# A change to a kernel

A Trainium2 kernel in Tile. Each change is traced through the code before it is run; then its result is given, and at the end why.

## The inputs

From the reference program:

~~~python
D_MODEL = 1024
BATCH = 1
SEQ = 512
DEPTH = 2
GRID_W = 64
CTX_LEN = 256
N_MIXERS = 2
N_POOL_GROUPS = 4
POOL_WINDOWS = (2, 4, 8, 16)
POOL_GROUP_DIM = D_MODEL // N_POOL_GROUPS
HEAD_DIM = 128
N_Q_HEADS = D_MODEL // HEAD_DIM
N_KV_HEADS = 2
Q_PER_KV = N_Q_HEADS // N_KV_HEADS
QKV_DIM = (N_Q_HEADS + 2 * N_KV_HEADS) * HEAD_DIM
ROPE_THETA = 10000.0
Q_BLOCK = 128
D_FF = 4 * D_MODEL
N_MOD = 6
EPS = 1e-6
N_POOL_LAYERS = (DEPTH + 1) // 2
N_ATTN_LAYERS = DEPTH // 2
kernel_name = 'hybrid_pool_attn_dit_block'
_drawn_inputs = setup_inputs
def setup_inputs(seed: int = 0) -> dict:
    key = jax.random.key(seed)
    ks = jax.random.split(key, 20)
    f32 = jnp.float32
    nrm = lambda k, shape: jax.random.normal(k, shape, f32)
    gain = lambda k, shape: 1.0 + 0.05 * nrm(k, shape)
    return {
        'x': nrm(ks[0], (BATCH, SEQ, D_MODEL)),
        'c': nrm(ks[1], (BATCH, D_MODEL)),
        'ctx': nrm(ks[2], (BATCH, CTX_LEN, D_MODEL)),
        'c_ctx': nrm(ks[3], (D_MODEL,)),
        'w_ada': nrm(ks[4], (DEPTH, D_MODEL, N_MOD * D_MODEL)) * (0.5 * D_MODEL ** -0.5),
        'b_ada': 0.01 * nrm(ks[5], (DEPTH, N_MOD * D_MODEL)),
        'g_mix_pre': gain(ks[6], (DEPTH, D_MODEL)),
        'g_mix_post': gain(ks[7], (DEPTH, D_MODEL)),
        'g_mlp_pre': gain(ks[8], (DEPTH, D_MODEL)),
        'g_mlp_post': gain(ks[9], (DEPTH, D_MODEL)),
        'w_pool': nrm(ks[10], (N_POOL_LAYERS, N_POOL_GROUPS, POOL_GROUP_DIM, POOL_GROUP_DIM)) * POOL_GROUP_DIM ** -0.5,
        'pool_scale': 1.0 + 0.1 * nrm(ks[11], (N_POOL_LAYERS, D_MODEL)),
        'w_qkv': nrm(ks[12], (N_ATTN_LAYERS, D_MODEL, QKV_DIM)) * D_MODEL ** -0.5,
        'g_q': gain(ks[13], (N_ATTN_LAYERS, HEAD_DIM)),
        'g_k': gain(ks[14], (N_ATTN_LAYERS, HEAD_DIM)),
        'w_o': nrm(ks[15], (N_ATTN_LAYERS, D_MODEL, D_MODEL)) * D_MODEL ** -0.5,
        'w_mlp_in': nrm(ks[16], (DEPTH, D_MODEL, D_FF)) * D_MODEL ** -0.5,
        'w_mlp_out': nrm(ks[17], (DEPTH, D_FF, D_MODEL)) * D_FF ** -0.5,
    }
def setup_inputs(seed=0):
    import zlib
    import numpy as np
    out = dict(_drawn_inputs(seed))
    spreads = {}
    factors = {'g_mix_pre': 3.306, 'g_mix_post': 2.891, 'g_mlp_post': 2.846, 'g_q': 8.0, 'g_k': 8.0}
    for name, (base, spread) in spreads.items():
        noise = np.random.default_rng([zlib.crc32(name.encode()), seed]).standard_normal(out[name].shape)
        drawn = base * np.exp(spread * noise) if base else spread * noise
        out[name] = __import__('jax').numpy.asarray(drawn.astype(out[name].dtype))
    for name, factor in factors.items():
        out[name] = (out[name] * factor).astype(out[name].dtype)
    return out
~~~

## The kernel

This version passes the check below. Parts that the changes do not touch are left out, as marked.

~~~python
from contextlib import ExitStack
import numpy as np
import concourse.bass as bass
from concourse import mybir
from concourse._compat import with_exitstack
from concourse.masks import make_identity
F32 = mybir.dt.float32
F32R = mybir.dt.float32r
BF16 = mybir.dt.bfloat16
AF = mybir.ActivationFunctionType
ALU = mybir.AluOpType
AX = mybir.AxisListType
PSUM = bass.MemoryType.PSUM
P = 128
D = 1024
KT = D // P
LAT = 512
CTX = 256
TOK = LAT + CTX
NL = LAT // P
NT = TOK // P
# ... lines 22 to 27 left out
HALO = 8
BW = P + 2 * HALO
SEGS = ((0, LAT), (LAT, CTX))
SH1, SC1, GT1, SH2, SC2, GT2 = range(6)
TC_OPTS = dict(schedule_with_timeline_sim=True)
class Steps:
    def __init__(self):
        self.items = []
    def at(self, t, fn, *args):
        self.items.append((t, len(self.items), fn, args))
    def run(self):
        for _, _, fn, args in sorted(self.items, key=lambda z: z[:2]):
            fn(*args)
@with_exitstack
def backbone(ctx: ExitStack, tc, x, c, ctx_in, c_ctx, w_ada, b_ada, g_mix_pre, g_mix_post,
             g_mlp_pre, g_mlp_post, w_pool, pool_scale, w_qkv, g_q, g_k, w_o, w_mlp_in,
             w_mlp_out, rope, band, out):
    nc = tc.nc
    sy, ve, sc, gp, te = nc.sync, nc.vector, nc.scalar, nc.gpsimd, nc.tensor
    const = ctx.enter_context(tc.tile_pool(name="const", bufs=1))
# ... lines 48 to 52 left out
    def residents(stack):
        pool = stack.enter_context(tc.tile_pool(name="residents", bufs=1, side="right"))
        return (pool.tile([P, NT, D], F32, name="xr"), pool.tile([P, 2, D], F32, name="gate"),
                pool.tile([P, D], BF16, name="junk"))
    xr, gate, junk = residents(held[0])
    psA = ctx.enter_context(tc.tile_pool(name="psA", bufs=2, space=PSUM))
    psB = ctx.enter_context(tc.tile_pool(name="psB", bufs=4, space=PSUM))
    spill = ctx.enter_context(tc.tile_pool(name="spill", bufs=1, space=bass.MemoryType.DRAM)).tile([P, NT, D], F32, name="spill")
    acc = const.tile([P, NT * D], F32, name="acc")
# ... lines 62 to 64 left out
    cond = const.tile([P, KT, 32], F32, name="cond")
    sel = const.tile([P, 32], F32, name="sel")
    mods = [const.tile([P, 48, 2], F32, name=f"mods{i}") for i in range(2)]
    avec = [[const.tile([P, KT, 2], F32, name=f"avec{i}{s}") for s in range(2)] for i in range(2)]
    nhalf = const.tile([P, 4], F32, name="nhalf")
    grow = const.tile([P, 2, HD], F32, name="grow")
    ra = const.tile([P, 2 * KT * TOK], F32R, name="ra")
# ... lines 72 to 77 left out
    def open_units():
# ... lines 79 to 81 left out
        unit.extend(units[:, 4096 * i: 4096 * (i + 1)] for i in range(2))
    hH = ra[:, 0:KT * TOK].rearrange("p (k n) -> p k n", n=TOK)
    hL = ra[:, KT * TOK:].rearrange("p (k n) -> p k n", n=TOK)
    accv = acc.rearrange("p (t n) -> p t n", n=D)
    def raw_load(src, width, pool=None):
        t = (pool or pools[0]).tile([P, 2048], F32, tag="raw", name="raw")
        d = sy.dma_start(t.rearrange("p (a b) -> p a b", b=width), src)
        if pinned[0]:
            tc.keep_in_program_order(d)
        return t
    def work_tile():
        return tmp.tile([P, D], F32, tag="t", name="work")
    def sm_tile(tag):
        return small.tile([P, 8], F32, tag=tag, name=tag, bufs=2 if tag == "gc" else 8)
    def split_halves(raw, hi, lo):
        for q in range(2):
            z = slice(1024 * q, 1024 * q + 1024)
            sc.copy(hi[:, z], raw[:, z])
            ve.tensor_tensor(out=lo[:, z], in0=raw[:, z], in1=hi[:, z], op=ALU.subtract)
    def split(raw, hi, lo, pin=False, pool_hi=False, pool_lo=False, q=None):
        if q is not None:
            raw, hi, lo = (z[:, 512 * q:512 * q + 512] for z in (raw, hi, lo))
        a = gp.tensor_copy(hi, raw) if pool_hi else sc.copy(hi, raw)
        if pin:
            tc.keep_in_program_order(a)
        b = (gp if pool_lo else ve).tensor_tensor(out=lo, in0=raw, in1=hi, op=ALU.subtract)
        if pin:
            tc.keep_in_program_order(b)
    HALVES, THIRDS = ((0, 512), (512, 512)), ((0, 512), (512, 256), (768, 256))
    class Ring:
        def __init__(self, slots, halves=False):
            self.slots, self.n, self.halves = slots, 0, halves
        def load(self, src, width, pin=False, wait=None):
            raw = raw_load(src, width, rawp)
# ... lines 116 to 120 left out
            elif wait is None:
                split(raw, hi, lo, pin)
            else:
                wait.append((raw, hi, lo))
            f = lambda a: a.rearrange("p (k n) -> p k n", n=width)
            return f(hi), f(lo)
    def mean_square(src, ss, n):
        sc.activation(junk[:, 0:src.shape[-1]], src, AF.Square, scale=float(D) ** -0.5, accum_out=ss[:, n:n + 1])
        sc.activation(ss[:, n + 4:n + 5], ss[:, n:n + 1], AF.Identity, bias=ss[:, n + 3:n + 4] if n else eps)
    def rstd(ss, parts):
        r = sm_tile("rs")
        gp.tensor_tensor(out=r[:, 0:1], in0=ss[:, parts + 3:parts + 4], in1=nhalf[:, 0:1], op=ALU.pow)
        return r
    def row_rstd(src):
        ss = sm_tile("ss")
        mean_square(src, ss, 0)
        return rstd(ss, 1)
    make_identity(nc, ident)
    onesr = const.tile([P, 2], F32R, name="onesr")
    ve.memset(nhalf, -0.5)
# ... lines 141 to 146 stand in the diff
    row = lambda a: a.rearrange("l (r p) -> (l r) p", p=P)
    xt = x.rearrange("b (t p) d -> p (b t) d", p=P)
    ct = ctx_in.rearrange("b (t p) d -> p (b t) d", p=P)
    xload = lambda t: sy.dma_start(xr[:, t, :], xt[:, t, :] if t < NL else ct[:, t - NL, :])
# ... lines 151 to 166 stand in the diff
    pp = psB.tile([P, 512], F32, tag="b", name="pp")
    te.transpose(pp[:, 128:256], pr2, ident)
    te.transpose(pp[:, 0:128], pr1, ident)
    ve.tensor_reduce(out=sel, in_=ident.rearrange("p (j c) -> p c j", c=32), axis=AX.X, op=ALU.add)
    sc.activation(cond[:, :, 0:2].rearrange("p k c -> p c k"),
                  pp[:, 160:176].rearrange("p (c k) -> p c k", k=KT), AF.Silu)
    ve.tensor_copy(cols, pp[:, 0:128])
    ve.tensor_copy(gpc, pp[:, 128:160])
    parts, seeded, stale = {}, {}, [0]
    adaps = {}
    def ada_mm(i, m, c0, width, u):
        nk = 2048 // width
# ... lines 179 to 202 stand in the diff
                         in1=cols[:, i * 48 + at: i * 48 + at + w].unsqueeze(2).broadcast_to([P, w, nc_]),
                         op=ALU.add)
        if m in (SC1, SC2):
            s = 0 if m == SC1 else 1
            g0 = 96 + s * 16 + i * KT + 2 * j
            ve.scalar_tensor_tensor(out=avec[i][s][:, 2 * j:2 * j + w, 0:nc_], in0=mods[i][:, at:at + w, 0:nc_],
                                    scalar=1.0,
                                    in1=cols[:, g0:g0 + w].unsqueeze(2).broadcast_to([P, w, nc_]),
                                    op0=ALU.add, op1=ALU.mult)
    def ada_sum(i, m, j, nc_, part):
        raw = raw_load(w_ada[i, :, m * D + j * 256: m * D + (j + 1) * 256]
                       .rearrange("(k p) n -> p k n", p=P), 256).rearrange("p (k n) -> p k n", n=256)
        rows = []
        for c in range(nc_):
            r = small.tile([P, 256], F32, tag="rows", name="rows", bufs=3)
            z = ve.tensor_scalar(out=r, in0=raw[:, 0, :], scalar1=cond[:, 0, c:c + 1], scalar2=None, op0=ALU.mult)
            rows.append(r)
            tc.keep_in_program_order(z)
        for k in range(1, KT):
            for c, r in enumerate(rows):
                ve.scalar_tensor_tensor(out=r, in0=raw[:, k, :], scalar=cond[:, k, c:c + 1], in1=r,
                                        op0=ALU.mult, op1=ALU.add)
        for c, r in enumerate(rows):
            ve.transpose(raw[:, c, :], r)
        ve.tensor_reduce(out=part.rearrange("p (c g) -> p c g", c=nc_),
                         in_=raw[:, 0:nc_, :].rearrange("p c (g q) -> p c g q", q=32), axis=AX.X, op=ALU.add)
    def ada_fin(i, m, parts, nc_):
        n = 4 * nc_
        ps = psB.tile([P, 512], F32, tag="b", name="psada")
        stale[0] = 4
        for a in range(4):
            te.matmul(ps[32 * a:32 * a + 32, 0:2 * n], sel,
                      parts.rearrange("p (u c b a) -> p a u b c", c=nc_, b=2, a=4)[:, a], start=True, stop=True)
        ada_out(i, m, 0, ps[:, 0:2 * n], nc_, 8)
    def gate_cols(i, m, ci):
        gc = sm_tile("gc")
        g0 = (0 if m == GT1 else 16) + i * KT
        z = ve.tensor_tensor(out=gc, in0=mods[i][:, m * KT:(m + 1) * KT, ci], in1=gpc[:, g0:g0 + KT],
                         op=ALU.mult)
        if (i, m) == (1, GT2):
            tc.keep_in_program_order(z)
        return gc
    def gate_rows(i, m, ci):
        gc = gate_cols(i, m, ci)
        for h in range(2):
            ps = psB.tile([P, 512], F32, tag="b", name="psg")
            for k in range(4):
                te.matmul(ps[:, k * P:(k + 1) * P], gc[:, 4 * h + k:4 * h + k + 1].broadcast_to([P, P]), ident,
                          start=True, stop=True)
            sc.copy(gate[:, ci, 512 * h:512 * h + 512], ps)
    def gate_diag(i, m, ci, to=None):
        to = ci if to is None else to
        gc = gate_cols(i, m, ci)
        gh = small.tile([P, 2, KT], F32R, tag="gh", name="gh", bufs=2)
        ve.tensor_copy(gh[:, 0, :], gc)
        ve.tensor_tensor(out=gh[:, 1, :], in0=gc, in1=gh[:, 0, :], op=ALU.subtract)
        dg = [tmp.tile([P, KT, P], F32R, tag="t", name="diag") for _ in range(2)]
        for z, d in enumerate(dg):
            ve.tensor_tensor(out=d, in0=ident.unsqueeze(1).broadcast_to([P, KT, P]),
                             in1=gh[:, z, :].unsqueeze(2).broadcast_to([P, KT, P]), op=ALU.mult)
        for h in range(2):
            ps = psB.tile([P, 512], F32, tag="b", name="psg")
            for z, d in enumerate(dg):
                te.matmul(ps, onesr[:, 0:1].broadcast_to([P, P]), d[:, 4 * h:4 * h + 4, :], start=(z == 0), stop=(z == 1))
            sc.copy(gate[:, to, 512 * h:512 * h + 512], ps)
    slot = [0] * NL + [1] * (NT - NL)
    def gated(t, dst, src, n0, n1, pool=False):
        return (gp if pool else ve).tensor_tensor(out=dst[:, n0:n1], in0=src, in1=gate[:, slot[t], n0:n1], op=ALU.mult)
    def residual(t, y, n0=0, n1=D):
        ve.scalar_tensor_tensor(out=xr[:, t, n0:n1], in0=y[:, n0:n1], scalar=rs[t][:, 0:1],
                                in1=xr[:, t, n0:n1], op0=ALU.mult, op1=ALU.add)
    def scaled(dst, t, r):
        ve.tensor_scalar(out=dst, in0=xr[:, t, :], scalar1=r[:, 0:1], scalar2=None, op0=ALU.mult)
    def modulated_pair(t, i, s, hi, lo, works, wide, fine, on_act):
# ... lines 277 to 279 left out
        else:
            place, split2 = lambda z, ks: z[:, ks, slice(t * P, (t + 2) * P)], lambda z: z
        ci = 0 if t < NL else 1
        sh = (SH1, SH2)[s] * KT
        pss = []
        for q in range(4):
            if not wide:
                ps = psB.tile([P, 2, 256], F32, tag="b", name="psx")
            elif q % 2 == 0:
                both = psA.tile([P, 4, 256], F32, tag="a", name="psx")
            if wide:
                ps = both[:, 2 * (q % 2):2 * (q % 2) + 2, :]
            for kk in range(2):
                k = 2 * q + kk
                for u in range(2):
                    te.transpose(ps[:, kk, u * P:(u + 1) * P], works[u][:, k * P:(k + 1) * P], ident)
            pss.append(ps)
        for q in range(4):
            h = works[q // 2][:, 512 * (q % 2):512 * (q % 2) + 512].rearrange("p (k n) -> p k n", n=256)
            for kk in range(2):
                k = 2 * q + kk
                sa, b = avec[i][s][:, k, ci:ci + 1], mods[i][:, sh + k, ci:ci + 1]
                if not on_act[k]:
                    ve.tensor_scalar(out=h[:, kk, :], in0=pss[q][:, kk, :], scalar1=sa, scalar2=b,
                                     op0=ALU.mult, op1=ALU.add)
                else:
                    sc.activation(h[:, kk, :], pss[q][:, kk, :], AF.Identity, scale=sa, bias=b)
            if fine:
                ks = slice(2 * q, 2 * q + 2)
                sc.copy(place(hi, ks), split2(h))
                ve.tensor_tensor(out=place(lo, ks), in0=split2(h), in1=place(hi, ks), op=ALU.subtract)
            elif q % 2:
                ks = slice(2 * q - 2, 2 * q + 2)
                h = works[q // 2].rearrange("p (k n) -> p k n", n=256)
                sc.copy(place(hi, ks), split2(h))
                ve.tensor_tensor(out=place(lo, ks), in0=split2(h), in1=place(hi, ks), op=ALU.subtract)
    gflat = gate.rearrange("p a n -> p (a n)")
    bands = gflat[:, 0:12 * BW].rearrange("p (v g n) -> p v g n", v=3, g=4)
    edges = gflat[:, 12 * BW:12 * BW + 64].rearrange("p (v g n) -> p v g n", v=2, g=4)
    for v, c in ((0, HALO), (1, P)):
# ... lines 320 to 341 stand in the diff
    def rows_b(t):
        scaled(accv[:, t, :], t, rs[t])
    def centred(k):
        for ci, (t0, ln) in enumerate(SEGS):
            sa = avec[0][0][:, k, ci:ci + 1]
            d = accv[:, t0 // P:(t0 + ln) // P, k * P:(k + 1) * P]
            hi, lo = (z[:, k, t0:t0 + ln].rearrange("p (t n) -> p t n", n=P) for z in (hH, hL))
            sc.activation(hi, d, AF.Copy, scale=sa)
            ve.scalar_tensor_tensor(out=lo, in0=d, scalar=sa, in1=hi, op0=ALU.mult, op1=ALU.subtract)
    def clipped():
        w = work_tile()
        for ci, (t0, ln) in enumerate(SEGS):
            ends = lambda z: z[:, :, t0:t0 + ln].rearrange("p k (a n) -> p k a n", n=HALO)[:, :, 0:ln // HALO:ln // HALO - 1, :]
            h = w[:, 128 * ci:128 * ci + 128].rearrange("p (k v n) -> p k v n", k=KT, v=2)
            e = w[:, 256 + 128 * ci:384 + 128 * ci].rearrange("p (k v n) -> p k v n", k=KT, v=2)
            ve.tensor_tensor(out=e.rearrange("p k v n -> p k (v n)"), in0=wsum,
                             in1=mods[0][:, SH1 * KT:SH1 * KT + KT, ci:ci + 1].broadcast_to([P, KT, 2 * HALO]),
                             op=ALU.mult)
            ve.tensor_tensor(out=h, in0=ends(hH), in1=ends(hL), op=ALU.add)
            ve.tensor_tensor(out=h, in0=h, in1=e, op=ALU.add)
            ve.tensor_copy(ends(hH), h)
            ve.tensor_tensor(out=ends(hL), in0=h, in1=ends(hH), op=ALU.subtract)
    wpH, wpL = rb[:, 0:2048], rb[:, 2048:4096]
    wp3H = wpH.rearrange("p (k n) -> p k n", n=256)
    wp3L = wpL.rearrange("p (k n) -> p k n", n=256)
    pw = []
    def pool_weights():
# ... lines 369 to 378 stand in the diff
        pss = [pp_[:, 0, :], pp_[:, 1, :]]
        for g in range(4):
            seq = [(a, b, k) for k in (2 * g, 2 * g + 1) for a, b in ((hH, wp3H), (hH, wp3L), (hL, wp3H))]
            for n, (a, b, k) in enumerate(seq):
                te.matmul(pss[g // 2][:, (g % 2) * 256:(g % 2 + 1) * 256], a[:, k, sl], b[:, k, :],
                          start=(n == 0), stop=(n == len(seq) - 1))
        mix[t] = pp_
    def pool_ms(t):
        ss = sm_tile("ss")
        for q in range(2):
            mean_square(mix[t][:, q], ss, q)
        rs[t] = rstd(ss, 2)
    def pool_b(t):
        for q in range(2):
            gated(t, accv[:, t, :], mix[t][:, q], 512 * q, 512 * q + 512)
    def norm_r(t, half=False):
        y = yg.pop(t, accv[:, t, :])
        for h in range(2 if half else 1):
            residual(t, y, *((512 * h, 512 * h + 512) if half else (0, D)))
    def norm_s(t, half=False):
# ... lines 399 to 401 left out
        ss = sm_tile("ss")
# ... lines 403 to 405 left out
    def norm_c(t, act, pool):
        r = rs[t][:, 0:1]
        if act:
            sc.activation(accv[:, t, :], xr[:, t, :], AF.Copy, scale=r)
        else:
            (gp if pool else ve).tensor_scalar(out=accv[:, t, :], in0=xr[:, t, :], scalar1=r, scalar2=None,
                                               op0=ALU.mult)
    turned = {}
    def turn_c(t, act):
# ... lines 415 to 420 left out
        else:
            ve.tensor_scalar(out=d, in0=xr[:, t, :], scalar1=r, scalar2=None, op0=ALU.mult)
    accp = acc.rearrange("p (q k n) -> p q k n", q=NT // 2, n=256)
    def turn_pair(q, on_act):
        src = turned.pop(q)
        for kk in range(4):
            ps = psB.tile([P, 2, 256], F32, tag="b", name="psx")
            for k in range(2):
                for u in range(2):
                    te.transpose(ps[:, k, u * P:(u + 1) * P], src[:, D * u + (2 * kk + k) * P:D * u + (2 * kk + k + 1) * P],
                                 ident)
            (sc.copy if on_act[kk] else ve.tensor_copy)(accp[:, q, 2 * kk:2 * kk + 2, :], ps)
    def modulated(k, on_act):
        for ci, qs in enumerate((slice(0, 2), slice(2, 3))):
            h = accp[:, qs, k, :]
            sa, b = avec[0][1][:, k, ci:ci + 1], mods[0][:, SH2 * KT + k, ci:ci + 1]
            if on_act:
                sc.activation(h, h, AF.Identity, scale=sa, bias=b)
            else:
                ve.tensor_scalar(out=h, in0=h, scalar1=sa, scalar2=b, op0=ALU.mult, op1=ALU.add)
        place = lambda z: z[:, k].rearrange("p (h q n) -> p q h n", h=2, n=P)
        h = accp[:, :, k, :].rearrange("p q (h n) -> p q h n", n=P)
        sc.copy(place(hH), h)
        ve.tensor_tensor(out=place(hL), in0=h, in1=place(hH), op=ALU.subtract)
    def norm_pair(t, i, s, hi, lo, wide, fine, on_act):
        modulated_pair(t, i, s, hi, lo, [accv[:, t, :], accv[:, t + 1, :]], wide, fine, on_act)
# ... lines 447 to 454 left out
    class Inner:
        def __init__(self, g, w, aH, aL, hid, chunks_of, ntok):
            self.w, self.a, self.ntok = w, (aH, aL), ntok
            self.hid = hid and [z.rearrange("p (f n) -> p f n", n=ntok) for z in hid]
            self.chunks, self.pieces = chunks_of(g)
            self.ps = {}
        def part(self, c, f, ks=range(KT)):
            (wH, wL), (aH, aL) = self.w, self.a
            if f not in self.ps:
                self.ps[f] = psA.tile([P, 2, 512], F32, tag="a", name="psin")
            ps, fs = self.ps[f], slice(f * P, (f + 1) * P)
            for k in ks:
                for n, (w, a) in enumerate(((wH, aH), (wH, aL), (wL, aH))):
                    for bank, o, t0, ln in self.chunks[c]:
                        te.matmul(ps[:, bank, o:o + ln], w[:, k, fs], a[:, k, t0:t0 + ln],
                                  start=(k == 0 and n == 0), stop=(k == KT - 1 and n == 2))
        def relu(self, f):
            r = work_tile()[:, 0:self.ntok]
            for b0, nb, ln, t0 in self.pieces:
                sc.activation(r[:, t0:t0 + nb * ln].rearrange("p (b n) -> p b n", n=ln),
                              self.ps[f][:, b0:b0 + nb, 0:ln], AF.Relu)
            return r
# ... lines 477 to 486 stand in the diff
                    self.part(c, f)
                if f and between:
                    between()
                self.square(f)
    ring = Ring(unit)
    place_of = [(t % 2) * 3 + t // 2 for t in range(NT)]
    HN = TOK // 2
    quad = lambda z, u, h: [z[:, 4 * u + k, HN * h:HN * h + HN] for k in range(4)]
    A11, A12, A21, A22 = ((quad(hH, u, h), quad(hL, u, h)) for h in range(2) for u in range(2))
    S = {}
    def sums():
        for t in (1, 2, 0, 3, 4, 5):
            tc.keep_in_program_order(sy.dma_start(spill[:, t], xr[:, t]))
# ... lines 500 to 502 left out
        f, parts[0] = pool.tile([P, 8520], F32R, name="sums"), pool.tile([P, 192], F32, name="parts")
        u = unit[0]
        n4 = 4 * HN
        at = {1: (f[:, 0:n4], f[:, n4:2 * n4]), 2: (f[:, 2 * n4:3 * n4], f[:, 3 * n4:4 * n4]),
              4: (u[:, 0:n4], u[:, n4:2 * n4])}
        k4 = lambda z: [z[:, HN * k:HN * k + HN] for k in range(z.shape[-1] // HN)]
        for n, (hi, lo) in at.items():
            S[n] = k4(hi), k4(lo)
        h3, l3 = f[:, 4 * n4:5 * n4], [u[:, 2 * n4:2 * n4 + 2 * HN], f[:, 5 * n4:5 * n4 + 2 * HN]]
        S[3] = k4(h3), [z for x in l3 for z in k4(x)]
        src = acc.rearrange("p (q u k h n) -> p u h k q n", u=2, k=4, h=2, n=P)
        def put(n, j, a, b, op):
            hs = slice(2 * HN * j, 2 * HN * j + 2 * HN)
            wide = lambda z: z.rearrange("p (k q n) -> p k q n", k=2, n=P)
            w = work_tile()[:, 0:2 * HN]
# ... lines 518 to 520 left out
            sc.copy(hi, w)
            ve.tensor_tensor(out=lo, in0=w, in1=hi, op=ALU.subtract)
            return wide(w)
        for j in range(2):
            a11, a21, a12, a22 = (src[:, u, h, 2 * j:2 * j + 2] for u in range(2) for h in range(2))
            w1 = put(1, j, a21, a22, ALU.add)
            w2 = put(2, j, w1, a11, ALU.subtract)
            put(4, j, a12, w2, ALU.subtract)
            put(3, j, a11, a21, ALU.subtract)
    def weights_sums(g):
# ... lines 531 to 534 left out
        def put(reg, src, n):
            hi, lo = reg[:, 0:n], reg[:, n:2 * n]
            sc.copy(k4(hi), src)
            ve.tensor_tensor(out=k4(lo), in0=src, in1=k4(hi), op=ALU.subtract)
# ... lines 539 to 541 left out
        tt = work_tile()
        t1, t2 = k4(tt[:, 0:512]), k4(tt[:, 512:1024])
        ve.tensor_tensor(out=t1, in0=b12, in1=b11, op=ALU.subtract)
        ve.tensor_tensor(out=t2, in0=b22, in1=t1, op=ALU.subtract)
        T1, T2 = put(unit[1][:, 2048:4096], k4(tt), 1024)
        tu = work_tile()
        ve.tensor_tensor(out=k4(tu[:, 0:512]), in0=b22, in1=b12, op=ALU.subtract)
        ve.tensor_tensor(out=k4(tu[:, 512:1024]), in0=b21, in1=t2, op=ALU.subtract)
        def put3(m0, nm, src):
            hi, lo = (z[:, 0:4, HN + P * m0:HN + P * (m0 + nm)].rearrange("p k (m n) -> p m k n", n=P) for z in (hH, hL))
            sc.copy(hi, src)
            ve.tensor_tensor(out=lo, in0=src, in1=hi, op=ALU.subtract)
            return [tuple([z[:, m, k] for k in range(4)] for z in (hi, lo)) for m in range(nm)]
        T3, T4 = put3(0, 2, tu.rearrange("p (m k n) -> p m k n", m=2, n=P))
        B22, = put3(2, 1, b22.unsqueeze(1))
        return [(B11, A11), (T1, S[1]), (T2, S[2]), (B21, A12), (T3, S[3]), (B22, S[4]), (T4, A22)]
    class Seven:
        def __init__(self, products, hid):
            self.products = products
            self.a, self.ntok = (hH, hL), TOK
            self.hid = [z.rearrange("p (f n) -> p f n", n=TOK) for z in hid]
        def chain(self, bank, n, start, stop):
            (wH, wL), (aH, aL) = self.products[n]
            for k in range(4):
                for m, (w, a) in enumerate(((wH, aH), (wH, aL), (wL, aH))):
                    te.matmul(bank, w[k], a[k], start=start and k == 0 and m == 0, stop=stop and k == 3 and m == 2,
                              skip_group_check=True)
        def run(self, between=None):
            px, py = (psA.tile([P, 2, 512], F32, tag="a", name="psin") for _ in range(2))
            a, b, c, e = px[:, 0, 0:HN], px[:, 1, 0:HN], py[:, 0, 0:HN], py[:, 1, 0:HN]
            r0, r1 = (work_tile()[:, 0:TOK] for _ in range(2))
            self.chain(a, 0, True, False)
            sc.copy(b, a)
            self.chain(e, 1, True, True)
            sc.copy(r1[:, 0:HN], e)
            self.chain(a, 2, False, False)
            sc.copy(c, a)
# ... lines 579 to 590 left out
            for f, r in enumerate((r0, r1)):
                sc.activation(r, r, AF.Square)
                sc.copy(hi[:, f, :], r)
                ve.tensor_tensor(out=lo[:, f, :], in0=r, in1=hi[:, f, :], op=ALU.subtract)
    def w_in(i, g, rg, pin=False, wait=None):
        return rg.load(w_mlp_in[i, :, g * 256:(g + 1) * 256].rearrange("(k p) n -> p k n", p=P), 256, pin, wait)
    def w_out(i, g, rg, pin=False):
        return rg.load(w_mlp_out[i, g * 256:(g + 1) * 256, :].rearrange("(k p) n -> p k n", p=P), D, pin)
    st = Steps()
    for t in range(NT):
        st.at([2.965, 5.5, 6.559, 8.059, 9.559, 12.094][t], rows_a, t)
        st.at([5.159, 8.462, 12.185, 11.882, 11.6, 13.1][t], rows_b, t)
    def ada_units(m, c0, width, times, fin):
# ... lines 604 to 622 stand in the diff
    raws = []
    st.at(58.95, lambda: first.append(Inner(0, w_in(0, 0, ring, False, raws), hH, hL, hids0[0], chunks0, TOK)))
    for q in range(4):
        st.at(61 + q, lambda q: split(*raws[0], False, False, False, q), q)
    st.at(66.95, open_units)
    order = (1, 2, 0, 3, 4, 5)
    for n, t in enumerate(order):
        p = [31.5, 34.7, 47.3, 50.4, 53.5, 56.6][n]
        y = [43.5, 44.5, 51.5, 54.6, 57.7, 60.8][n]
        st.at(p, pool_a, t)
        st.at(p + 3, pool_ms, t)
        st.at(y, pool_b, t)
# ... lines 635 to 639 left out
    for k in range(KT):
# ... lines 641 to 646 left out
    def out_mm(i, parts, t, cols=HALVES):
        at_ = place_of[t] if i == 0 else t
        ts_ = slice(at_ * P, (at_ + 1) * P)
        seeded[t] = i == 0 and parts[0][0] > 0 and len(parts) == 1 and t in (1, 4) and stale[0] <= 0
        stale[0] -= 2
        pss = [psB.tile([P, 512], F32, tag="b", name="pso") for _ in cols]
        if seeded[t]:
            for (c0, w), ps in zip(cols, pss):
                sc.copy(ps, accv[:, t, c0:c0 + w])
        seq = [(a, f, w) for (_, (hi, lo), (wH, wL)) in parts for f in range(2)
               for a, w in ((hi, wH), (hi, wL), (lo, wH))]
        order = [(n, h) for n in range(len(seq)) for h in range(len(cols))]
        if len(parts) > 1:
            order.sort(key=lambda z: (z[0] >= (9 if cols == HALVES else 0), z[1]))
        for n, h in order:
            a, f, w = seq[n]
            te.matmul(pss[h][:, 0:cols[h][1]], a[:, f, ts_], w[:, f, cols[h][0]:sum(cols[h])],
                      start=(n == 0 and not seeded[t]), stop=(n == len(seq) - 1), skip_group_check=seeded[t])
        pso[t] = pss
    def out_ev(i, parts, t, cols=HALVES):
# ... lines 667 to 673 stand in the diff
                ve.tensor_tensor(out=d, in0=d, in1=ps[:, 0:w], op=ALU.add)
    def finish(i, parts, order, last, also=()):
        st = Steps()
        for z in also:
            st.at(*z)
        for n, t in enumerate(order):
            cols = THIRDS if (i, t) == (1, NL - 1) else HALVES
            st.at(5.2 * n, out_mm, i, parts, t, cols)
            st.at(5.2 * n + 5.2, out_ev, i, parts, t, cols)
            last(st, n, t)
        st.run()
    def mlp0(inner, hids, order, extra, mid, last, before_last):
        aH, aL = inner.a
        one = lambda z: Ring([z], True)
# ... lines 688 to 692 left out
        for g in range(NG - 1):
# ... lines 694 to 704 left out
            else:
                for t in range(NT):
# ... lines 707 to 710 left out
    def mlp1(inner, last):
        nonlocal xr, gate, junk
        for t in range(NL):
            sy.dma_start(spill[:, t], xr[:, t])
# ... lines 715 to 727 left out
        M = [accv[:, 4:6, 0:512], accv[:, 2:4, 512:1024], accv[:, 0:2, 0:512], accv[:, 2:4, 0:512],
             m7, accv[:, 4:6, 512:1024], accv[:, 0:2, 512:1024]]
        operand = [0, 1, 2, 3, 4, 0, 1]
        def put(slot_, src, pin=False):
            hi, lo = slot_
            for z in (sc.copy(hi, src), ve.tensor_tensor(out=lo, in0=src, in1=hi, op=ALU.subtract)):
                if pin:
                    tc.keep_in_program_order(z)
        def both(n, a, b, op, pin=False):
            w = h2(work_tile()[:, 0:n])
            z = ve.tensor_tensor(out=w, in0=a, in1=b, op=op)
            if pin:
                tc.keep_in_program_order(z)
# ... lines 741 to 745 left out
        def squares(inner, q):
            for f in range(2):
                inner.part(len(inner.chunks) - 1, f)
                sc.activation(F[:, q, f, :], inner.relu(f), AF.Square)
            return F[:, q, :, 0:256], F[:, q, :, 256:512]
        def product(n, first_):
            (aH, aL), (wH, wL) = X[operand[n]], W[n]
            for t in range(2):
                ps = psB.tile([P, 512], F32, tag="b", name="pso")
                seq = [(a[:, f, t * P:t * P + P], w[:, f, :]) for f in range(2) for a, w in ((aH, wH), (aH, wL), (aL, wH))]
                for m, (a, w) in enumerate(seq):
                    te.matmul(ps, a, w, start=(m == 0), stop=(m == len(seq) - 1))
                if first_:
                    sc.copy(M[n][:, t], ps)
# ... lines 760 to 765 left out
        for p in range(NG // 2 - 1):
            put(W[0], b11, p == 0)
            put(W[1], both(1024, b22, b12, ALU.subtract, p == 0), p == 0)
# ... lines 769 to 771 left out
            put(X[1], both(512, a11, a21, ALU.subtract))
            t1 = both(1024, b12, b11, ALU.subtract, p == 0)
            t2 = both(1024, b22, t1, ALU.subtract, p == 0)
            put(W[4], t1, p == 0)
            t4 = both(1024, t2, b21, ALU.subtract, p == 0)
# ... lines 777 to 783 left out
            w1 = both(512, a21, a22, ALU.add)
# ... lines 785 to 788 left out
            w2 = both(512, w1, a11, ALU.subtract)
            put(X[0], w2)
            product(1, p == 0)
            put(X[1], both(512, a12, w2, ALU.subtract))
# ... lines 793 to 801 left out
        for q in range(2):
# ... lines 803 to 807 left out
            wo_.append((hi, lo))
# ... lines 809 to 811 left out
        for q in range(2):
            last_.append(inner_of(NG - 2 + q, half_(4 + q)))
            last_[q].run()
            if q == 0:
# ... lines 816 to 820 left out
                add(m4, m7_, m4, ALU.subtract)
                add(m7_, m7_, m5)
        closing.close()
        xr, gate, junk = residents(ctx)
        for t in range(NL):
            sy.dma_start(xr[:, t], spill[:, t])
        finish(1, [(NG - 2 + q, last_[q].hid, wo_[q]) for q in range(2)], range(NL), last, ((5.1, gate_diag, 1, GT2, 0),))
    dual = [(0, GT2, 2), (1, SC1, 2), (1, SH1, 2)]
    lone = [(1, m, 1) for m in (GT1, SC2, SH2)]
    work, due = [], []
    for n in range(12):
        work.append((*dual[n // 4], n % 4, 64 * (n // 4 % 2)))
        work.append((*lone[n // 4], n % 4, 128 + 32 * (n // 4 % 2)))
    def ada_step():
# ... lines 835 to 837 left out
        if work:
            i, m, nc_, j, at = work.pop(0)
            ada_sum(i, m, j, nc_, parts[0][:, at + 8 * nc_ * j:at + 8 * nc_ * j + 8 * nc_])
            if j == 3:
                due.append((2, i, m, parts[0][:, at:at + 32 * nc_], nc_))
    def mid0(g):
        if g:
            ada_step()
    def head_gains():
        sy.dma_start(grow[:, 0, :], g_q[0].partition_broadcast(P))
        sy.dma_start(grow[:, 1, :], g_k[0].partition_broadcast(P))
        ve.tensor_scalar(out=grow[:, 0, :], in0=grow[:, 0, :], scalar1=float(HD) ** -0.5, scalar2=None, op0=ALU.mult)
    def extra0(g):
        if g == 1:
            pinned[0] = False
        if g == 4:
            head_gains()
# ... lines 855 to 861 stand in the diff
    vL = rb[:, 4608:6144].rearrange("p (t n) -> p t n", n=256)
    q32 = acc[:, 0:NL * D].rearrange("p (t n) -> p t n", n=D)
    tabs = acc[:, 4 * D:6 * D].rearrange("p (w s t n) -> p w s t n", w=2, s=2, t=NL)
    swap = lambda a, o: a.rearrange("p (h o d) -> p h o d", o=2, d=32)[:, :, o, :]
    def rope_load():
        ropes = rope.rearrange("s (t p) n -> p s t n", p=P)
        for w in range(2):
            for s in range(2):
                sy.dma_start(tabs[:, w, s], ropes[:, s])
    def rope_tables():
        for w in (1, 0):
            g = grow[:, w, :]
            ve.tensor_tensor(out=tabs[:, w, 0], in0=tabs[:, w, 0],
                             in1=g.unsqueeze(1).broadcast_to([P, NL, HD]), op=ALU.mult)
            for o in range(2):
                d = tabs[:, w, 1].rearrange("p t (h o d) -> p t h o d", o=2, d=32)[:, :, :, o, :]
                ve.tensor_tensor(out=d, in0=d, in1=swap(g, 1 - o).unsqueeze(1).broadcast_to([P, NL, 2, 32]),
                                 op=ALU.mult)
    b3 = lambda a: a.rearrange("p (h d) -> p h d", d=HD)
    def project(t, ws):
        ps = psB.tile([P, 512], F32, tag="b", name="psq")
        sl = slice(t * P, (t + 1) * P)
        for k in range(KT):
            wH, wL = ws[k // 4]
            for n, (a, w) in enumerate(((hH, wH), (hH, wL), (hL, wH))):
                te.matmul(ps, a[:, k, sl], w[:, k % 4, :], start=(k == 0 and n == 0),
                          stop=(k == KT - 1 and n == 2))
        return ps
    def head_rstd(ps, nh):
        ss, ms, r = sm_tile("ss"), sm_tile("ms"), sm_tile("rs")
        for h in range(nh):
            sc.activation(junk[:, 0:HD], ps[:, h * HD:(h + 1) * HD], AF.Square, accum_out=ss[:, h:h + 1])
        gp.tensor_scalar(out=ms[:, 0:nh], in0=ss[:, 0:nh], scalar1=1.0 / HD, scalar2=EPS, op0=ALU.mult, op1=ALU.add)
        gp.tensor_tensor(out=r[:, 0:nh], in0=ms[:, 0:nh], in1=nhalf[:, 0:nh], op=ALU.pow)
        return r
    def head_norm(ps, r, nh, w, t, out_):
        n = nh * HD
        kn = work_tile()
        a = kn[:, 0:n]
        ve.tensor_tensor(out=b3(a), in0=b3(ps[:, 0:n]), in1=r[:, 0:nh].unsqueeze(2).broadcast_to([P, nh, HD]),
                         op=ALU.mult)
        if t >= NL:
            ve.tensor_tensor(out=b3(out_), in0=b3(a), in1=grow[:, w, :].unsqueeze(1).broadcast_to([P, nh, HD]),
                             op=ALU.mult)
            return
        b = kn[:, 512:512 + n]
        for o in range(2):
            s4 = lambda z, q: z.rearrange("p (h e o d) -> p h e o d", e=2, o=2, d=32)[:, :, :, q, :]
            ve.tensor_tensor(out=s4(b, o), in0=s4(a, 1 - o),
                             in1=swap(tabs[:, w, 1, t, :], o).unsqueeze(1).broadcast_to([P, nh, 2, 32]),
                             op=ALU.mult)
        ve.tensor_tensor(out=b3(a), in0=b3(a), in1=tabs[:, w, 0, t, :].unsqueeze(1).broadcast_to([P, nh, HD]),
                         op=ALU.mult)
        ve.tensor_tensor(out=out_, in0=a, in1=b, op=ALU.add)
    chunks, qring, raw0 = {}, [], []
    def w_chunk(ch, kk, wait=None, pin=False):
        chunks.setdefault(ch, []).append(
            qring[0].load(w_qkv[0, 512 * kk:512 * kk + 512, 512 * ch:512 * ch + 512]
                      .rearrange("(k p) n -> p k n", p=P), 512, pin, wait))
    pj = {}
    def norm_a(t, cols=HALVES):
        ss = sm_tile("ss")
        for n, (c0, w) in enumerate(cols):
            mean_square(accv[:, t, c0:c0 + w], ss, n)
        rs[t] = rstd(ss, len(cols))
    def norm_g(t, pool=False, cols=HALVES):
        yg[t] = work_tile()
        for c0, w in cols:
            z = gated(t, yg[t], accv[:, t, c0:c0 + w], c0, c0 + w, pool)
            if cols == THIRDS:
                tc.keep_in_program_order(z)
    def kv_a(t):
        pj[t] = project(t, chunks[2])
    def kv_e(t):
        ps = pj[t]
        sc.copy(vH[:, t, :], ps[:, 256:512])
        ve.tensor_tensor(out=vL[:, t, :], in0=ps[:, 256:512], in1=vH[:, t, :], op=ALU.subtract)
        pj[t] = ps, head_rstd(ps, NKV)
    def kv_b(t):
        ps, r = pj[t]
# ... lines 942 to 944 left out
    def kv_c(t):
        kf = pj[t]
        pk = psB.tile([P, 512], F32, tag="b", name="pk")
        for h in range(NKV):
            te.transpose(pk[:, h * P:(h + 1) * P], kf[:, h * HD:(h + 1) * HD], ident)
        pk3 = pk[:, 0:256].rearrange("p (h n) -> p h n", n=P)
        sl = slice(t * P, (t + 1) * P)
        sc.copy(kTH[:, :, sl], pk3)
        ve.tensor_tensor(out=kTL[:, :, sl], in0=pk3, in1=kTH[:, :, sl], op=ALU.subtract)
# ... lines 954 to 956 left out
        ps = pj[ch, t]
        pj[ch, t] = ps, head_rstd(ps, 4)
    def q_b(ch, t):
        ps, r = pj[ch, t]
        head_norm(ps, r, 4, 0, t, q32[:, t, 512 * ch:512 * ch + 512])
    def last0(st, n, t):
# ... lines 963 to 974 left out
        if t < NL:
# ... lines 976 to 980 left out
        if n == 5:
            st.at(18.4, rope_load)
            st.at(18.4, rope_tables)
            st.at(5.5, lambda: split(*raw0[0], True, False, True))
            raws = []
            st.at(31.3, w_chunk, 2, 1, raws)
            st.at(31.3, lambda: split(*raws[0], False, False, True, 0))
            st.at(31.301, lambda: split(*raws[0], False, False, True, 1))
            st.at(31.302, lambda: split(*raws[0], False, False, True, 2))
            st.at(31.303, lambda: split(*raws[0], False, True, False, 3))
            st.at(52, w_chunk, 0, 0, raws)
            st.at(52.01, lambda: split(*raws[1], True, False, False))
            st.at(61, w_chunk, 0, 1, raws)
            st.at(61.01, lambda: split(*raws[2], True, False, False))
            st.at(61.1, w_chunk, 1, 0, raws)
            st.at(61.11, lambda: split(*raws[3], True, False, False))
            st.at(83, w_chunk, 1, 1, raws)
            st.at(83.01, lambda: split(*raws[4], True, False, False))
            attention(st, 102.5, 2.7)
            output(st, 102.5 + 2.7 * 43.691)
    def before0():
        nonlocal xr, gate, junk
        S["held"].close()
        xr, gate, junk = residents(held[1])
        gate_diag(0, GT2, 0)
        gate_diag(0, GT2, 1)
        for t in (4, 5, 0, 1, 2, 3):
            sy.dma_start(xr[:, t], spill[:, t])
        qring.append(Ring([unit[0], unit[2], unit[1]]))
# ... lines 1010 to 1015 left out
    pTH = unit[2][:, 0:NT * LAT].rearrange("p (s n) -> p s n", n=LAT)
    pTL = unit[1][:, 0:NT * LAT].rearrange("p (s n) -> p s n", n=LAT)
    pbuf = lambda i: (xr[:, 4, 0:TOK], xr[:, 5, 0:TOK], gate[:, 1, 0:TOK], acc[:, 4 * D:4 * D + TOK])[i]
    aring = Ring([ra[:, 8192:12288], unit[0], unit[1], unit[2]])
    def wo_unit(ch, kk, wait=None):
# ... lines 1021 to 1030 left out
        ve.tensor_tensor(out=qL, in0=pq, in1=qH, op=ALU.subtract)
    def s_scores(i):
# ... lines 1033 to 1035 left out
        ps = psA.tile([P, 2, 512], F32, tag="a", name="pss")
# ... lines 1037 to 1042 left out
        sm = sm_tile("sm")
        ve.tensor_reduce(out=sm[:, 0:1], in_=v, axis=AX.XY, op=ALU.max, negate=True)
# ... lines 1045 to 1047 left out
    def s_norm(i):
        sm, p = smx[i], pbuf(i % 4)
# ... lines 1050 to 1054 left out
    def s_turn(i):
        _, t = steps[i]
# ... lines 1057 to 1078 left out
        ve.tensor_tensor(out=oL[:, h, qs], in0=po[:, 0:256], in1=oH[:, h, qs], op=ALU.subtract)
# ... lines 1080 to 1092 left out
        for c0, width in attn_cols(ch, t):
# ... lines 1094 to 1104 left out
        for n, ((c0, width), ps) in enumerate(zip(attn_cols(ch, t), ps1[t])):
# ... lines 1106 to 1111 left out
        at = lambda i, fn, *args: st.at(base + unit_t * i, fn, *args)
# ... lines 1113 to 1125 left out
        for kk in range(2):
# ... lines 1127 to 1137 left out
        at = lambda i, fn, *args: st.at(base + i, fn, *args)
# ... lines 1139 to 1182 left out
def _pool_bands():
# ... lines 1184 to 1198 left out
    bands = np.concatenate([inner, edges], axis=1).astype(np.float32)
    sums = bands[:, 4 * BW:].astype(np.float64).sum(0).reshape(2, 4, HALO).transpose(1, 0, 2)
    sums = np.broadcast_to(np.repeat(sums, 2, axis=0).reshape(1, -1), (P, 16 * KT)).astype(np.float32)
# ... lines 1202 to 1217 left out
~~~

## The check

Each version is built for the chip and then run in the instruction-level simulator with its race detector on. The run must end, and the outputs must be finite and agree with the reference within bounds. A version can fail by a data race, a semaphore race, a deadlock, NaN or inf, wrong values, a read of memory that it has not written, or a refusal by the build. The simulator fills memory that was never written with NaN and refuses most reads of bytes that still belong to an earlier tile. Tile gives a tile its slot at its first write; tiles of one tag take their slots in the order in which the code first writes them, while other ready work may be reordered; a deadlock over slots is found when the kernel is built.

## Change 1, to the kernel above

~~~diff
--- before.py
+++ after.py
@@ -141,6 +141,7 @@
     ve.memset(eps, EPS)
     ve.memset(cond, 0.0)
     ve.tensor_scalar(out=onesr, in0=ident[:, 0:2], scalar1=0.0, scalar2=1.0, op0=ALU.mult, op1=ALU.add)
+    sc.activation(sm_tile("sm")[:, 7:8], nhalf[:, 0:1], AF.Silu)
     pr1 = work_tile()[:, 0:P]
     pr2 = work_tile()[:, 0:P]
     ve.memset(pr2, 0.0)
@@ -151,16 +152,16 @@
     xload(0)
     sy.dma_start(pr2[32:40, :], row(c))
     sy.dma_start(pr2[40:48, :], c_ctx.rearrange("(r p) -> r p", p=P))
+    sy.dma_start(gate.rearrange("p a n -> p (a n)")[:, 8 * BW:12 * BW + 64], band[:, 0:4 * BW + 64])
     xload(1)
     sy.dma_start(pr2[0:16, :], row(g_mix_post))
     sy.dma_start(pr2[16:32, :], row(g_mlp_post))
     xload(2)
-    sy.dma_start(gate.rearrange("p a n -> p (a n)")[:, 8 * BW:12 * BW + 64], band[:, 0:4 * BW + 64])
+    sy.dma_start(pr1[0:96, :], row(b_ada))
     xload(3)
-    sy.dma_start(pr1[0:96, :], row(b_ada))
     sy.dma_start(pr1[96:112, :], row(g_mix_pre))
+    sy.dma_start(pr1[112:128, :], row(g_mlp_pre))
     xload(4)
-    sy.dma_start(pr1[112:128, :], row(g_mlp_pre))
     xload(5)
     wsum = grow.rearrange("p a n -> p (a n)")[:, 0:16 * KT].rearrange("p (k n) -> p k n", k=KT)
     sy.dma_start(wsum, band[:, 4 * BW + 64:].rearrange("p (k n) -> p k n", k=KT))
@@ -179,24 +180,26 @@
         raw = raw_load(w_ada[i, u * nk * P:(u + 1) * nk * P, m * D + c0:m * D + c0 + width]
                        .rearrange("(k p) n -> p k n", p=P), width).rearrange("p (k n) -> p k n", n=width)
         if u == 0:
-            adaps[i, m, c0] = [psB.tile([P, 512], F32, tag="b", name="psada") for _ in range(width // 512)]
+            adaps[i, m, c0] = psB.tile([P, 512], F32, tag="b", name="psada")
+        ps = adaps[i, m, c0]
         for kk in range(nk):
             k = u * nk + kk
-            q = 32 * (k % 4)
-            for h, ps in enumerate(adaps[i, m, c0]):
+            for h in range(width // 512):
+                q = 32 * (h * nk + kk)
                 te.matmul(ps[q:q + 32, :], cond[:, k, :], raw[:, kk, 512 * h:512 * h + 512],
-                          start=(k < 4), stop=(k >= 4), skip_group_check=True)
+                          start=(u == 0), stop=(k >= KT - nk), skip_group_check=True)
     def ada_sel(i, m, c0, width):
-        pss = adaps.pop((i, m, c0))
-        rows = work_tile()[:, 0:width]
-        for h, ps in enumerate(pss):
-            ve.transpose(rows[:, 512 * h:512 * h + 512], ps)
-        nb = width // P
+        ps = adaps.pop((i, m, c0))
+        rows = work_tile()[:, 0:512]
+        ve.transpose(rows, ps)
         v = rows.rearrange("p (b a x) -> p a x b", a=4, x=32)[:, :, 0:2, :]
+        n, nb = width // 512, width // P
         for a in range(4):
-            te.matmul(pss[0][32 * a:32 * a + 32, 0:2 * nb].rearrange("p (b c) -> p c b", c=2), sel, v[:, a],
-                      start=True, stop=True)
-        ada_out(i, m, c0 // 256, pss[0][:, 0:2 * nb], 2, nb)
+            for h in range(n):
+                z = slice(P // n * h, P // n * (h + 1))
+                te.matmul(ps[32 * a:32 * a + 32, 8 * h:8 * h + 8].rearrange("p (b c) -> p c b", c=2),
+                          sel[z], v[z, a], start=True, stop=True)
+        ada_out(i, m, c0 // 256, ps[:, 0:2 * nb], 2, nb)
     def ada_out(i, m, j, ps, nc_, w=2):
         at = m * KT + 2 * j
         ve.tensor_tensor(out=mods[i][:, at:at + w, 0:nc_], in0=ps.rearrange("p (b c) -> p b c", c=nc_),
@@ -320,22 +323,31 @@
         ve.tensor_copy(bands[:, v], bands[:, 2])
         ve.tensor_copy(bands[:, v, :, c:c + HALO], edges[:, v])
     means = {}
-    def mean_mm(k):
+    def mean_mm(k, q, narrow=False):
         g = k // 2
-        ps = psA.tile([P, 2, 512], F32, tag="a", name="psm")
-        for q, n in ((0, NL), (1, NT - NL)):
-            for i in range(n):
-                v = 0 if i == 0 else (1 if i == n - 1 else 2)
-                lo = max(i * P - HALO, 0)
-                hi = min((i + 1) * P + HALO, n * P)
-                c0 = lo - (i * P - HALO)
-                te.matmul(ps[:, q, lo:hi], accv[:, q * NL + i, k * P:(k + 1) * P],
-                          bands[:, v, g, c0:c0 + hi - lo], start=(i == 0), stop=(i == n - 1),
-                          skip_group_check=True)
-        means[k] = ps
+        if q == 0:
+            if narrow:
+                means[k] = [psB.tile([P, 512], F32, tag="b", name="psm") for _ in range(2)]
+            else:
+                both = psA.tile([P, 2, 512], F32, tag="a", name="psm")
+                means[k] = [both[:, z, :] for z in range(2)] + [both]
+        n = (NL, NT - NL)[q]
+        for i in range(n):
+            v = 0 if i == 0 else (1 if i == n - 1 else 2)
+            lo = max(i * P - HALO, 0)
+            hi = min((i + 1) * P + HALO, n * P)
+            c0 = lo - (i * P - HALO)
+            te.matmul(means[k][q][:, lo:hi], accv[:, q * NL + i, k * P:(k + 1) * P],
+                      bands[:, v, g, c0:c0 + hi - lo], start=(i == 0), stop=(i == n - 1),
+                      skip_group_check=True)
     def mean_ev(k, on_act):
-        (sc.copy if on_act else ve.tensor_copy)(accv[:, :, k * P:(k + 1) * P],
-                                                means.pop(k).rearrange("p q (t n) -> p (q t) n", n=P)[:, 0:NT, :])
+        ps, d = means.pop(k), accv[:, :, k * P:(k + 1) * P]
+        tiles = lambda z: z.rearrange("p (t n) -> p t n", n=P)
+        if len(ps) == 3:
+            (sc.copy if on_act else ve.tensor_copy)(d, ps[2].rearrange("p q (t n) -> p (q t) n", n=P)[:, 0:NT, :])
+        else:
+            sc.copy(d[:, 0:NL], tiles(ps[0]))
+            ve.tensor_copy(d[:, NL:NT], tiles(ps[1][:, 0:CTX]))
     rs, mix, yg, first = {}, {}, {}, []
     def rows_a(t):
         rs[t] = row_rstd(xr[:, t, :])
@@ -369,10 +381,15 @@
         wraw = raw_load(w_pool[0].rearrange("g (k p) n -> p (g k) n", p=P), 256)
         pscale = rawp.tile([P, 2048], F32, tag="raw", name="pscale")[:, 0:D]
         sy.dma_start(pscale, pool_scale[0].partition_broadcast(P))
-        w4 = wraw.rearrange("p (g k n) -> p g k n", k=2, n=256)
-        ve.tensor_tensor(out=w4, in0=w4, in1=pscale.rearrange("p (g n) -> p g n", n=256).unsqueeze(2)
-                         .broadcast_to([P, 4, 2, 256]), op=ALU.mult)
-        pw.append((wraw, wpH, wpL))
+        pw.extend((wraw, pscale))
+    def pool_split(g):
+        z = slice(512 * g, 512 * g + 512)
+        wraw, pscale = pw
+        w4 = wraw[:, z].rearrange("p (k n) -> p k n", n=256)
+        ve.tensor_tensor(out=w4, in0=w4, in1=pscale[:, 256 * g:256 * g + 256].unsqueeze(1).broadcast_to([P, 2, 256]),
+                         op=ALU.mult)
+        sc.copy(wpH[:, z], wraw[:, z])
+        ve.tensor_tensor(out=wpL[:, z], in0=wraw[:, z], in1=wpH[:, z], op=ALU.subtract)
     def pool_a(t):
         sl = slice(t * P, (t + 1) * P)
         pp_ = psA.tile([P, 2, 512], F32, tag="a", name="pspool")
@@ -477,10 +494,9 @@
         def square(self, f):
             hi, lo = self.hid
             r = self.relu(f)
-            q = work_tile()[:, 0:self.ntok]
-            sc.activation(hi[:, f, :], r, AF.Square)
-            ve.tensor_tensor(out=q, in0=r, in1=r, op=ALU.mult)
-            ve.tensor_tensor(out=lo[:, f, :], in0=q, in1=hi[:, f, :], op=ALU.subtract)
+            sc.activation(r, r, AF.Square)
+            sc.copy(hi[:, f, :], r)
+            ve.tensor_tensor(out=lo[:, f, :], in0=r, in1=hi[:, f, :], op=ALU.subtract)
         def run(self, between=None):
             for f in range(2):
                 for c in range(len(self.chunks)):
@@ -604,19 +620,21 @@
         for u, t in enumerate(times):
             st.at(t, ada_mm, 0, m, c0, width, u)
         st.at(fin, ada_sel, 0, m, c0, width)
-    st.at(13.5, pool_weights)
-    st.at(17, lambda: split(*pw[0], False, False, False))
-    ada_units(SC1, 0, 512, (18.3, 21), 21.5)
-    ada_units(SC1, 512, 512, (23.7, 26.4), 26.9)
+    ada_units(SC1, 0, 512, (14, 17), 17.1)
+    st.at(17.2, pool_weights)
+    ada_units(SC1, 512, 512, (23.7, 26.4), 26.5)
     ada_units(GT1, 0, 1024, (29.1, 31.8, 33, 35), 35.1)
     ada_units(SH1, 0, 1024, (39.9, 42.6, 45.3, 47), 47.1)
     ada_units(SC2, 0, 1024, (50.7, 53.4, 56.1, 58.8), 58.9)
     ada_units(SH2, 0, 512, (64.2, 66.9), 66.91)
     ada_units(SH2, 512, 512, (66.92, 66.93), 66.94)
     for k in range(KT):
-        st.at(13.2 + 1.75 * k, mean_mm, k)
-        st.at(14.5 + 1.75 * k, mean_ev, k, k % 2 == 0)
-        st.at([22.2, 23.2, 24.2, 25.2, 28, 29, 30, 31][k], centred, k)
+        st.at([12.5, 12.6, 12.7, 17, 18.7, 20.4, 22.1, 23.8][k], mean_mm, k, 0, k == 2)
+        st.at([13.2, 13.3, 13.4, 17.01, 18.71, 20.41, 22.11, 23.81][k], mean_mm, k, 1)
+        st.at([15, 15.5, 16, 18.5, 20.2, 21.9, 23.6, 25.3][k], mean_ev, k, k % 2 == 0)
+        st.at([20, 21, 22, 23, 28, 29, 30, 31][k], centred, k)
+    for g in range(4):
+        st.at([24, 25, 27, 28][g], pool_split, g)
     for c in range(2):
         st.at(43 + .1 * c, gate_rows, 0, GT1, c)
     st.at(47.2, clipped)
@@ -667,7 +685,7 @@
         for (c0, w), ps in zip(cols, pso[t]):
             d = accv[:, t, c0:c0 + w]
             if parts[0][0] == 0:
-                ve.tensor_copy(d, ps)
+                sc.copy(d, ps)
             elif seeded[t]:
                 sc.copy(d, ps)
             else:
@@ -855,7 +873,7 @@
         if g:
             ada_step()
         if g == 2:
-            sc.activation(sm_tile("sm")[:, 7:8], nhalf[:, 0:1], AF.Exp)
+            tc.keep_in_program_order(sc.activation(sm_tile("sm")[:, 7:8], nhalf[:, 0:1], AF.Exp))
     kTH = rb[:, 0:1536].rearrange("p (h n) -> p h n", n=TOK)
     kTL = rb[:, 1536:3072].rearrange("p (h n) -> p h n", n=TOK)
     vH = rb[:, 3072:4608].rearrange("p (t n) -> p t n", n=256)
~~~

### Trace

1. The diff, hunk by hunk.
- H1: adds a ScalarE Silu from `nhalf[:, 0:1]` into a new "sm" tile.
- H2: reorders the sync DMAs into `gate`, `pr1` and `xr`.
- H3: `ada_mm` takes one psB "b" tile instead of `width // 512`, with a new quadrant `q` and new flags; `ada_sel` transposes 512 columns and runs matmuls on `sel[z]`, `v[z, a]`.
- H4: `mean_mm(k, q, narrow)` split by segment; k = 2 uses two psB tiles; `mean_ev` gets two forms.
- H5: `pool_weights` only loads; `pool_split(g)` scales and splits into `wpH`, `wpL`.
- H6: `square` works in place on `r`.
- H7: new step times.
- H8: the first `out_ev` copy moves to ScalarE.
- H9: the Exp warm-up is pinned.

2. H1. `ve.memset(nhalf, -0.5)` is printed above the new line, so the read follows a write. The output column is never read.

3. H2. The destinations are unchanged: `pr1` rows 0:96, 96:112 and 112:128 are all loaded before `te.transpose(pp[:, 0:128], pr1, ident)`. The band load still precedes `ve.tensor_copy(bands[:, v], bands[:, 2])`.

4. H3, `ada_mm`, width 512. nk = 4, u = 0, 1, h = 0, so q = 32·kk. At u = 0, k = 0..3 start quadrants 0..3. At u = 1, k = 4..7 accumulate with `k >= 4`. This equals the old k % 4 mapping.

5. `ada_mm`, width 1024. nk = 2, u = 0..3, q = 32·(2h + kk).
- u = 0: k = 0 writes q = 0 (h = 0) and q = 64 (h = 1); k = 1 writes q = 32 and q = 96; all have start.
- u = 1, 2: same quadrants, no start.
- u = 3: k = 6, 7, stop since k ≥ 6.
Does one start clear another group's bits? The Trainium skill, "PSUM — Partial Sum Buffer", states that a first matmul clears its bank only on the quadrants it writes. Each quadrant gets one start, on 32 partitions and 512 columns. The inputs span all 128 partitions, so these are column tiles only. Quadrants 0 and 1 hold columns 0:512, quadrants 2 and 3 hold columns 512:1024.

6. `ada_sel`, arithmetic. `ve.transpose(rows, ps)` turns 32×32 blocks: rows[32Q + j, 32B + i] = ps[32Q + i, 32B + j], with B = 4b + a. `v[p, a, x, b]` keeps x = 0, 1. `sel[p, c]` is 1 where p % 32 = c, from the reduce over `ident`. For n = 1, z = 0:128 sums four quadrants into columns 0:8, and 2·nb = 8. For n = 2, h = 0 sums partitions 0:64 into columns 0:8 and h = 1 sums 64:128 into columns 8:16. Block b' = 4h + b gives element 512h + 128b + 32a + j on partition 32a + j, which `ada_out` reads as `ps[:, 0:16]`. The values are right. The start of h = 1 clears the bits of h = 0's columns, but nothing accumulates there afterwards.

7. `ada_sel`, bank use for n = 2 (GT1 at 35.1, SH1 at 47.1, SC2 at 58.9). Run the loop:
- a = 0, h = 0: operands `sel[0:64]`, `v[0:64, 0]`, array rows 0:64, output partitions 0:32, columns 0:8.
- a = 0, h = 1: operands `sel[64:128]`, `v[64:128, 0]`, rows 64:128, output partitions 0:32, columns 8:16.
- a = 3, h = 0 then 1: the same two row ranges, partitions 96:128.
`ps` is one [P, 512] fp32 tile, which is one bank. Each consecutive pair is therefore two different row tiles writing one bank and one quadrant, 8 fp32 columns each.
Does anything separate them? Both read `rows`, which was written once before the loop, so no other engine's wait falls between them. Their outputs are disjoint, and both sit on the TensorE queue. The Trainium skill, "TensorE: Matmul & The Clock Gate", states that matmuls on distinct row groups run concurrently; they start and end in program order but overlap. The PSUM page quoted in step 5 adds that different row tiles must not access one bank at once, that software has to synchronise them, and that a collision was measured from 4 fp32 columns up. Tile gives two TensorE instructions queue order only, which does not cover different row tiles in one bank. The old code used full-height `sel` and `v[:, a]`, one row tile. This is an unordered bank conflict, met first at GT1.

8. H4, tiles and flags. The `mean_mm(k, 1)` call omits `narrow` and reuses `means[k]`, set at q = 0: 12.5 before 13.2, 12.7 before 13.4, 23.8 before 23.81. Segment 0 writes columns 0:136, 120:264, 248:392, 376:512; segment 1 writes 0:136, 120:256. For k = 2, `mean_ev` reads `ps[0]` whole on ScalarE and `ps[1][:, 0:256]` on VectorE, two separate banks, all written.

9. H7, inputs of `mean_mm`. q = 0 reads `accv` tiles 0..3, written by `rows_b` at 5.159, 8.462, 12.185, 11.882, all before 12.5. q = 1 reads tiles 4, 5, written at 11.6 and 13.1, before 13.2.

10. H7, slots. psA, 2 slots: k = 0, 1 take both and are read at 15 and 15.5; k = 3 at 17 is read at 18.5; k = 4 at 18.7. Never more than two are live. psB, 4 slots: two tiles for k = 2 (12.7, 13.4, read at 16) and the SC1 tile (14 to 17.1); `pp` is read earlier. That fits. "raw": `wraw` and `pscale` now live from 17.2 to 28, and the ada units at 23.7 and 26.4 need another slot in between, a third if `raw_load`'s default pool is `rawp`. The pool's `bufs` lines are left out, so no deadlock can be shown or excluded.

11. H7, `centred(k)`. k = 0..3 at 20..23 follow `avec` (17.1) and `mean_ev` at 15, 15.5, 16, 18.5. k = 4..7 at 28..31 follow 26.5 and 25.3.

12. H5. `wraw[:, 512g:512g + 512]` is group g's two k blocks, scaled by `pscale[:, 256g:256g + 256]`. All four groups are split by 28, and `pool_a` starts at 31.5.

13. H6, H8, H9. `r` squared in fp32 and then split matches the form in `Seven.run`; one "t" tile fewer is held. `sc.copy(d, ps)` reads psB from ScalarE, a legal operand, after the stop matmul. The pin fixes only the ScalarE order of an instruction that depends on `nhalf` and one of 8 "sm" slots.

14. Weighing. The values trace correctly in steps 4 to 6, 8, 11 and 12. The "raw" slot count of step 10 would be met at build time, but its deciding line is unseen. The conflict of step 7 stands on printed lines and occurs on every schedule, four pairs per 1024-wide call. The forecast is a PSUM bank conflict in `ada_sel` for GT1.

Verdict before the run: it fails with a data race (chance of passing: 22 in 100).

### Result

The version failed with a data race.

~~~text
PsumBankConflict: PSUM bank conflict (core 0): PE WRITE(psada_335) and the earlier PE WRITE(psada_335) both use PSUM bank 7, partitions 0-31, and nothing orders them: the earlier instruction is PE instruction #139 and engine PE is only synchronized with PE instructions through #138. PSUM collision: two Tensor Engine matmuls from different row tiles (stationary operands at SBUF partitions 0 and 64, tiling mode 64x32) write the same PSUM bank quadrant (partitions 0-31 and 0-31) without ordering. The PE array runs different row tiles of one tiling mode concurrently; on trn2 this is NRT error 1004 (PSUM_COLLISION) at 4 or more fp32 columns per matmul and silently wrong sums at 1-2 columns.
Prior Instruction I-425 :  PE Matmult wait:S[DVE_49]>=54 out=[dt.float32@psada_335_set:[[512, 32], [1, 2], [2, 4]]] in=[dt.float32@work_423_set:[[1024, 64], [1, 2], [128, 4]], dt.float32@sel_91_set:[[32, 64], [1, 32]]] start_tensor_calc=True stop_tensor_calc=True tile_size=(64, 32) tile_position=(0, 0) 
Current Instruction I-426 :  PE Matmult out=[dt.float32@psada_335_set+8:[[512, 32], [1, 2], [2, 4]]] in=[dt.float32@work_423_set+65536:[[1024, 64], [1, 2], [128, 4]], dt.float32@sel_91_set+2048:[[32, 64], [1, 32]]] start_tensor_calc=True stop_tensor_calc=True tile_size=(64, 32) tile_position=(64, 0) 
~~~

## Trying a fix

Step 7 of the trace found this fault: I-425 and I-426 are its h = 0 and h = 1 matmuls, with `sel[z]` at partitions 0 and 64, writing `psada_335` in bank 7, partitions 0-31. Full-height operands cure it: zeroed halves of `rows` keep the two sums apart.

~~~diff
--- before.py
+++ after.py
@@ -191,13 +191,15 @@
     def ada_sel(i, m, c0, width):
         ps = adaps.pop((i, m, c0))
-        rows = work_tile()[:, 0:512]
-        ve.transpose(rows, ps)
+        rows = work_tile()[:, 0:width]
+        n, nb = width // 512, width // P
+        if n > 1:
+            ve.memset(rows, 0.0)
+        for h in range(n):
+            z = slice(P // n * h, P // n * (h + 1))
+            ve.transpose(rows[z, 512 * h:512 * h + 512], ps[z, :])
         v = rows.rearrange("p (b a x) -> p a x b", a=4, x=32)[:, :, 0:2, :]
-        n, nb = width // 512, width // P
         for a in range(4):
-            for h in range(n):
-                z = slice(P // n * h, P // n * (h + 1))
-                te.matmul(ps[32 * a:32 * a + 32, 8 * h:8 * h + 8].rearrange("p (b c) -> p c b", c=2),
-                          sel[z], v[z, a], start=True, stop=True)
+            te.matmul(ps[32 * a:32 * a + 32, 0:2 * nb].rearrange("p (b c) -> p c b", c=2), sel, v[:, a],
+                      start=True, stop=True)
         ada_out(i, m, c0 // 256, ps[:, 0:2 * nb], 2, nb)
     def ada_out(i, m, j, ps, nc_, w=2):
~~~

Every selection matmul now spans 128 partitions, so `ps` sees one row tile. At width 1024, blocks 0 to 3 hold partitions 0:64 and blocks 4 to 7 hold 64:128, with zeros elsewhere; the 16 sums are unchanged. No extra tile is taken. New risks are the two 64-partition transposes and shifted VectorE timing. The failing version reached simulation, so its build found no slot deadlock; a later fault may still be hidden. Chance of passing: 84 in 100.

The patched version passed the check.

The run confirms that with full-height `sel` and `v[:, a]` the conflict is gone and the outputs agree; the patched version was not run on a chip. The patch cures the fault and keeps the change's single "b" tile. It gives up, at width 1024, the single 512-column transpose: a memset and two 64-partition transposes into 1024 columns replace it. No other printed matmul shows the same slip.

## Why change 1 failed

The rule comes from the Trainium skill, "PSUM — Partial Sum Buffer", and the message agrees: different row tiles of one tiling mode must not write one bank and quadrant at once, and software must order them. At 8 fp32 columns per matmul, the skill's measurement gives error 1004, so a run on a chip would be expected to end with that error too (not run). Before the change, full-height `sel` and `v[:, a]` kept these matmuls on one row tile.

The trace in hindsight. The forecast was right, and step 7 decided it. Its "met first at GT1" is likely, but the message does not name the call. Step 10's "raw" count rested on left-out lines: the pool's `bufs`, and whether `raw_load`'s default pool is `rawp`. The result settles the doubt about a deadlock, though not the count itself, since the kernel built without a slot deadlock, and the patched version keeps the same `pool_weights` and `pool_split` times.

To carry over. When a change slices matmul operands along partitions (here `sel[z]`, `v[z, a]` starting at 0 and 64), check whether back-to-back matmuls from different row tiles write the same PSUM bank and quadrant. Disjoint columns and TensorE queue order do not separate them.
